# A change to a kernel

A Trainium2 kernel in raw Bass. Each change is traced through the code before it is run; then its result is given, and at the end why.

## The inputs

From the reference program:

~~~python
D_MODEL = 1024
BATCH = 1
SEQ = 256
DEPTH = 2
CHUNK = 64
N_MIXERS = 2
N_A = (DEPTH + 1) // 2
N_B = DEPTH // 2
NORM_EPS = 1e-6
MLA_HEADS = 8
QK_NOPE = 128
QK_ROPE = 64
QK_HEAD = QK_NOPE + QK_ROPE
V_HEAD = 128
Q_LORA = 384
KV_LORA = 256
ROPE_BASE = 10000.0
Q_BLOCK = 128
LRU_WIDTH = D_MODEL
LRU_HEADS = 8
LRU_BLOCK = LRU_WIDTH // LRU_HEADS
CONV_WIDTH = 4
LRU_C = 8.0
DENSE_FF = 2816
N_EXPERTS = 8
TOP_K = 2
EXPERT_FF = 3584
MAX_POS_OFFSET = 8192
kernel_name = "hybrid_mla_rglru_moe_stream_encoder"
~~~

The reference program's inputs, by name, type and shape:

~~~text
x: float32 [1, 256, 1024]
positions: int32 [1, 256]
norm_mix: float32 [2, 1024]
norm_ffn: float32 [2, 1024]
mla_w_in: float32 [1, 1024, 704]
mla_g_qa: float32 [1, 384]
mla_w_qb: float32 [1, 384, 1536]
mla_g_kva: float32 [1, 256]
mla_w_kvb: float32 [1, 256, 2048]
mla_g_qn: float32 [1, 192]
mla_g_kn: float32 [1, 192]
mla_w_o: float32 [1, 1024, 1024]
lru_w_in: float32 [1, 1024, 2048]
lru_b_in: float32 [1, 2048]
lru_conv_w: float32 [1, 4, 1024]
lru_conv_b: float32 [1, 1024]
lru_w_gate_a: float32 [1, 8, 128, 128]
lru_b_gate_a: float32 [1, 8, 128]
lru_w_gate_i: float32 [1, 8, 128, 128]
lru_b_gate_i: float32 [1, 8, 128]
lru_lambda: float32 [1, 1024]
lru_w_out: float32 [1, 1024, 1024]
lru_b_out: float32 [1, 1024]
ffn_w1: float32 [1, 1024, 2816]
ffn_w3: float32 [1, 1024, 2816]
ffn_w2: float32 [1, 2816, 1024]
moe_w_router: float32 [1, 1024, 8]
moe_b_router: float32 [1, 8]
moe_w1: float32 [1, 8, 1024, 3584]
moe_w3: float32 [1, 8, 1024, 3584]
moe_w2: float32 [1, 8, 3584, 1024]
~~~

## The kernel

This version passes the check below. Parts that the changes do not touch are left out, as marked.

~~~python
from contextlib import ExitStack
import numpy as np
import concourse.bass as bass
from concourse import mybir
ALU = mybir.AluOpType
ACT = mybir.ActivationFunctionType
AX = mybir.AxisListType
F32 = mybir.dt.float32
F32R = mybir.dt.float32r
I32 = mybir.dt.int32
U32 = mybir.dt.uint32
P = 128
BANK = 512
SBUF_BASE, SBUF_END = 16512, 229344
NORM_EPS = 1e-6
ROPE_BASE = 10000.0
UNIT = 2048
RAW_SLOTS = 14
ATT_SLOTS = 5
HI_SLOTS = 6
AHEAD = 5
MOE_AHEAD = 3
GROUP = 2
NEG = -1.0e30
MISS = 1000.0
# ... lines 26 to 31 left out
class Region:
    def __init__(self, nc, base, size):
        self.nc, self.base, self.at, self.end = nc, base, base, base + size
    def take(self, name, shape, dtype=F32):
        size = 4 * int(np.prod(shape[1:]))
        tensor = self.nc.alloc_sbuf_tensor_at(name, shape, dtype, offset=self.at)
        self.at += (size + 31) // 32 * 32
        assert self.at <= self.end, (name, self.at, self.end)
        return tensor
    def skip(self, size):
        part = Region(self.nc, self.at, size)
# ... lines 43 to 45 left out
class Chain:
    def __init__(self, engine, sem):
        self.engine, self.sem, self.count = engine, sem, 0
    def step(self, instruction):
        instruction.then_inc(self.sem, 1)
        self.count += 1
    def settle(self):
        self.engine.wait_ge(self.sem, self.count)
    def link(self, instruction):
        self.step(instruction)
        self.settle()
def encoder_trunk(nc, x, positions, norm_mix, norm_ffn, mla_w_in, mla_g_qa, mla_w_qb, mla_g_kva,
# ... lines 58 to 61 left out
    _, SEQ, D = x.shape
    TT = SEQ // P
    KD = D // P
# ... lines 65 to 68 left out
    NOPE = mla_w_kvb.shape[2] // HEADS - V_HEAD
# ... lines 70 to 75 left out
    LRU_HEADS, E = lru_w_gate_a.shape[1], moe_w1.shape[1]
# ... lines 77 to 102 left out
    LSTEPS = LRU_HEADS // 2
# ... lines 104 to 107 left out
    U_O = [add((0, rows_of(lru_w_out[0], 2 * s, 2))) for s in range(LSTEPS)]
# ... lines 109 to 131 left out
    N_BODY = len(body_units)
# ... lines 133 to 155 left out
    res = sbuf.take("residual", [P, TT, D])
    act_both = sbuf.take("act_both", [P, 2, KD * SEQ], F32R)
    act_hi, act_lo = act_both[:, 0, :], act_both[:, 1, :]
    mid = sbuf.skip(18432)
    raw_region = sbuf.skip(RAW_SLOTS * UNIT * 4)
    hi_region = sbuf.skip(HI_SLOTS * UNIT * 4)
# ... lines 162 to 167 left out
    ident = sbuf.take("ident", [P, P])
# ... lines 169 to 171 left out
    ones = sbuf.take("ones", [P, P])
    before = sbuf.take("before", [P, P])
    slot_ids = sbuf.take("slot_ids", [P, 2 * P])
    expert_ids = sbuf.take("expert_ids", [P, E])
    w_router = sbuf.take("w_router", [P, KD, E])
    b_router = sbuf.take("b_router", [P, E])
    sumsq = sbuf.take("sumsq", [P, 8])
    rstd = sbuf.take("rstd", [P, 8])
    minus_half = sbuf.take("minus_half", [P, 16])
    rank = sbuf.take("rank", [P, TT, E])
    gates = sbuf.take("gates", [P, TT, E, 2])
# ... lines 183 to 189 left out
    def over(base, size):
        return Region(nc, base, size)
# ... lines 192 to 211 left out
    homes = [m.at] + [raw_region.base + slot_of(N_PRE - RAW_SLOTS + s) * UNIT * 4 for s in range(KEPT)]
    xc, ra, iu, tm, ly_hi, ly_lo = [], [], [], [], [], []
    for s, home in enumerate(homes):
        m = over(home, UNIT * 4)
        for bufs, name in ((xc, "xb_conv"), (ra, "r_then_a"), (iu, "i_then_y"), (tm, "t_then_mult")):
            bufs.append(m.take(f"{name}{s}", [P, 2, SEQ]))
        ly_hi.append(over(home + 2048, 2048).take(f"lru_y_hi{s}", [P, 2, SEQ], F32R))
        ly_lo.append(over(home + 6144, 2048).take(f"lru_y_lo{s}", [P, 2, SEQ], F32R))
    a_squared = gate = xc
# ... lines 221 to 227 stand in the diff
    hT_hi = m.take("expert_hT_hi", [P, CHUNK], F32R)
    hT_lo = m.take("expert_hT_lo", [P, CHUNK], F32R)
    m = over(hi_region.base + MOE_AHEAD * UNIT * 4, (HI_SLOTS - MOE_AHEAD) * UNIT * 4)
    in_hi = m.take("expert_in_hi", [P, KD, GROUP * P], F32R)
# ... lines 232 to 237 stand in the diff
    hcat = far.take("hcat", [P, TT, CAT])
    lat_at = far.at
    lat_hi = far.take("latent_hi", [P, LAT, SEQ], F32R)
# ... lines 241 to 244 left out
    act_squares = over(far.at, 5120).take("act_key_squares", [P, KV_LORA + HEADS * NOPE])
    qT = far.take("qT_nope", [P, HEADS, SEQ])
    qrT = far.take("qT_rope", [P, HEADS, SEQ])
    squares = over(far.at, 5632).take("key_squares", [P, KV_LORA + 2 * ROPE + HEADS * NOPE])
# ... lines 249 to 282 left out
    with ctx:
        ps = ctx.enter_context(nc.psum_tensor("ps", [P, 8, BANK], F32))
        def sem(name):
            return ctx.enter_context(nc.semaphore(name))
# ... lines 287 to 289 left out
        unit_used = sem("unit_used")
# ... lines 291 to 297 left out
        sq_act, sq_dve = sem("sq_act"), sem("sq_dve")
        rstd_ready = sem("rstd_ready")
# ... lines 300 to 303 left out
        res_ready = sem("res_ready")
# ... lines 305 to 327 left out
        y_ready, y_hi_ready, y_lo_ready = sem("y_ready"), sem("y_hi_ready"), sem("y_lo_ready")
        lam_exp, lam_ready = sem("lam_exp"), sem("lam_ready")
        w_gained = sem("w_gained")
# ... lines 331 to 336 stand in the diff
        sel_ready, gathered, slots_picked = sem("sel_ready"), sem("gathered"), sem("slots_picked")
        in_hi_ready, in_lo_ready = sem("in_hi_ready"), sem("in_lo_ready")
        gate_col_ready, token_ready = sem("gate_col_ready"), sem("token_ready")
# ... lines 340 to 345 left out
        dve_own, pool_own, out_sem = sem("dve_own"), sem("pool_own"), sem("out_sem")
        R_PRE = 3 * 2 * TT
        block = ctx.enter_context(nc.Block())
        def experts(engine, body, prologue=None, last=None, extra=None):
# ... lines 350 to 365 left out
        def column(e):
            return slice(e, e + 1) if isinstance(e, int) else bass.ds(e, 1)
# ... lines 368 to 379 left out
        TURN_BANK = dict(zip(TURN_ORDER, (0, 1, 2, 3, 0, 1, 2, 3, 0, 4, 5, 1, 6, 7)))
# ... lines 381 to 384 left out
        def _(sp):
            sp.dma_start(rows[0:R_FFN, :], vectors[0][1]).then_inc(mix_landed, 16)
            for c in range(2):
                for i in range(TT):
                    at = slice(c * BANK, (c + 1) * BANK)
                    sp.dma_start(res[:, i, at], x[0, i * P:(i + 1) * P, at]).then_inc((x_landed, x2_landed)[c], 16)
            for g, parts in enumerate(units):
                if g <= N_ATT:
                    users = [u for u in range(g) if slot_of(u) == slot_of(g)]
                    if users:
                        sp.wait_ge(unit_used, users[-1] + 1)
# ... lines 396 to 403 left out
                else:
                    sp.wait_ge(unit_used, g - RAW_SLOTS + 1)
                for c0, src in parts:
                    n, w = src.shape[1], src.shape[2]
                    dst = raw[slot_of(g)][:, c0:c0 + n * w].rearrange("p (k n) -> p k n", k=n)
                    sp.dma_start(dst, src).then_inc(raw_landed[slot_of(g)], 16)
            def one_pass(base, d, e):
                one = slice(e, e + 1) if isinstance(e, int) else bass.ds(e, 1)
                w1, w3, w2 = (w[0, one] for w in (moe_w1, moe_w3, moe_w2))
                for u, (name, k0, n, c0, w) in enumerate(body_units):
                    src = {"w1": w1, "w3": w3, "w2": w2}[name][:, k0 * P:(k0 + n) * P, c0:c0 + w]
                    slot = slot_of(N_PRE + u)
                    dst = raw[slot][:, :].rearrange("p (k n) -> p k n", k=n)
                    if isinstance(base, int) and base + d * N_BODY + u < RAW_SLOTS:
                        sp.wait_ge(unit_used, min(N_PRE + u - RAW_SLOTS + KEPT + 1, N_PRE))
                    else:
                        sp.wait_ge(unit_used, base + (d * N_BODY + N_PRE + u - RAW_SLOTS + 1))
                    sp.dma_start(dst, src.rearrange("o (k p) n -> p (o k) n", p=P)).then_inc(raw_landed[slot], 16)
            def body(n, e, off):
                base = held(sp, n * N_BODY)
# ... lines 424 to 430 left out
        def _(pool):
            own = Chain(pool, pool_own)
            def power(dst, src, n, scale, bias, done):
                own.link(pool.tensor_scalar(dst, src, scale, bias, ALU.mult, ALU.add))
                pool.tensor_tensor(dst, dst, minus_half[:, 0:n], ALU.pow).then_inc(done, 1)
            def norm(i):
                pool.wait_ge(sq_act, i + 1)
                pool.wait_ge(sq_dve, i + 1)
# ... lines 439 to 441 left out
            pool.affine_select(out=ident[:], in_=ident[:], compare_op=ALU.not_equal, fill=1.0,
                               base=0, pattern=[[-1, P]], channel_multiplier=1).then_inc(const_ready, 1)
            for r, src in vectors[1:]:
                pool.dma_start(rows[r:r + src.shape[0], :], src).then_inc(vec_landed, 16)
# ... lines 446 to 450 left out
            pool.dma_start(w_router[:], moe_w_router[0].rearrange("(k p) e -> p k e", p=P)).then_inc(small_landed, 16)
# ... lines 452 to 459 left out
            own.step(pool.affine_select(out=before[:], in_=before[:], compare_op=ALU.is_gt, fill=0.0,
                                        base=0, pattern=[[1, P]], channel_multiplier=-1))
# ... lines 462 to 470 left out
            pool.memset(sumsq[:, 7:8], 0.0).then_inc(const_ready, 1)
# ... lines 472 to 474 left out
            pool.tensor_tensor(rstd[:, 2:6], rstd[:, 2:6], minus_half[:, 0:4], ALU.pow).then_inc(lat_rstd, 1)
            for half in range(2):
                pool.wait_ge(k_meaned, half + 1)
                at = rsh[:, 0, :].rearrange("p (i h) -> p i h", h=HEADS)[:, :, 4 * half:4 * half + 4]
                ms = ssh[:, 0, :].rearrange("p (i h) -> p i h", h=HEADS)[:, :, 4 * half:4 * half + 4]
                pool.tensor_tensor(at, ms, minus_half[:, 0:8].rearrange("p (i h) -> p i h", i=TT),
                                   ALU.pow).then_inc(head_rstd, 1)
            for j in range(PAIRS):
                pool.wait_ge(head_sq_act, HEADS + 2 * (j + 1))
                pool.wait_ge(head_sq, TT + 2 * (j + 1))
                at = rsh[:, 1, :].rearrange("p (i h) -> p i h", h=HEADS)[:, :, 2 * j:2 * j + 2]
                ms = ssh[:, 1, :].rearrange("p (i h) -> p i h", h=HEADS)[:, :, 2 * j:2 * j + 2]
# ... lines 487 to 494 stand in the diff
            pool.wait_ge(rows_stored, 16 * TT)
            pool.wait_ge(res_ready, R_PRE)
            for i in range(TT):
                pool.dma_start(out[0, i * P:(i + 1) * P, :], res[:, i, :]).then_inc(out_sem, 16)
# ... lines 499 to 546 left out
        def _(pe):
# ... lines 548 to 568 left out
            pe.transpose(ps[:, 0, 0:R_FFN], rows[0:R_FFN, :], ident[0:R_FFN, 0:R_FFN]).then_inc(rows_turned, 1)
            warm(6)
            def turn_norm(i):
                src = xn if i else res
# ... lines 573 to 585 left out
            def turn_latents(*chunks):
                for c in chunks:
                    bank, half = lat_place(c)
# ... lines 589 to 641 left out
            def turn(kind, p):
                bank = TURN_BANK[kind, p]
                for kk in range(1 if kind == "QR" else 2):
                    for i in range(TT):
                        if kind == "K":
                            src = kn[:, i, 2 * p + kk, :]
                        elif kind == "Q":
                            src = qn[:, i, 2 * p + kk, 0:NOPE]
                        else:
                            t, q = (kr, 2 * p + kk) if kind == "R" else (qr, p)
                            src = t[:, i, 2 * q:2 * q + 2, :].rearrange("p h d -> p (h d)")
# ... lines 653 to 709 left out
            def turn_probs(h):
# ... lines 711 to 715 left out
                for j in range(3):
                    ins = pe.transpose(ps[:, 4 + h % 2, j * P:(j + 1) * P], pr[h % 4][:, j * P:(j + 1) * P],
                                       ident[:])
                ins.then_inc(probs_turned, 1)
            def values(h):
# ... lines 721 to 724 left out
                    pe.wait_ge(kqT_dve, 6)
                    pe.wait_ge(kqT_act, 8)
                pe.matmul(ps[:, 6 + h % 2, 0:SEQ], vt[:, 0, h, :], prT[h % 2][:, 0:SEQ],
# ... lines 728 to 738 stand in the diff
                            ins.then_inc(unit_used if (i, c) == (TT - 1, 1) else sum_ready, 1)
                    return
                for kk in range(2):
                    for i in range(TT):
                        a = chunk_parts(kk, i)
                        for c in range(2):
                            ins = product(ps[:, 2 * i + c, :], a, cols_of(g, kk * D + c * BANK, BANK),
                                          first and kk == 0, False)
                ins.then_inc(unit_used, 1)
# ... lines 748 to 769 left out
            def ffn_up(g, s, which):
                use(g)
                for c in range(2):
                    bank = 4 + 2 * which + c
                    for k in range(KD):
# ... lines 775 to 777 left out
                        def whole():
                            return pe.matmul(ps[:, bank, :].rearrange("p (j t) -> p j t", j=2), w[0],
                                             act_both[:, :, k * SEQ:(k + 1) * SEQ], start=k == 0, stop=k == KD - 1)
# ... lines 781 to 785 left out
                ins.then_inc(unit_used, 1)
            def ffn_down(s):
                pe.wait_ge(f_lo_ready, s + 1)
                if s == 0:
                    pe.wait_ge(res_ready, 4)
# ... lines 791 to 807 left out
            def lru_in(g, bank, counted=True):
                use(g)
                for c in range(2):
                    for k in range(KD):
                        if g == U_X[0] and c == 0:
                            pe.wait_ge(act_lo_ready, 2 * KD + k + 1)
                        ins = product(ps[:, bank, c * SEQ:(c + 1) * SEQ],
# ... lines 815 to 824 stand in the diff
                pe.wait_ge(sig_ready, 4 * s)
                pe.wait_ge(xc_lo_ready, s + 1)
                for a in range(2):
# ... lines 828 to 832 left out
            def bias_rows():
                pe.wait_ge(res_ready, 8)
# ... lines 835 to 858 left out
            lru_gates(3, unit_used, 2)
# ... lines 860 to 864 left out
            bias_rows()
            lru_out(0)
            lru_out(1)
# ... lines 868 to 906 stand in the diff
                col = d * P
                first = n + d if isinstance(n, int) else None
                def split(u):
                    pe.wait_ge(lo_ready, u_base + (u0 + u + 1))
                def turn(t):
                    pe.wait_ge(h_ready, t_base + (t0 + t + 1))
                    if t == 0:
                        if first is None:
                            pe.wait_ge(token_ready, held(pe, n + 1))
                        else:
                            pe.wait_ge(token_ready, min(first + 2, E))
# ... lines 918 to 921 left out
                def pick_slots(e, c, number):
                    pe.wait_ge(sel_ready, held(pe, number * TT))
# ... lines 924 to 934 left out
                def up(table, t, first_bank):
                    c0, w = MCOLS[t]
                    for j in range(UPS[t]):
                        u = table[t, j]
                        split(u)
                        if t == 0 and table is M_W1:
                            if first is not None and first < GROUP:
# ... lines 942 to 945 left out
                        name, k0, nk, _, _ = body_units[u]
                        for k in range(nk):
                            kk = k0 + k
                            a = (in_hi[:, kk, col:col + P], in_lo[:, kk, col:col + P])
                            for b in range(w // BANK):
                                ins = product(ps[:, first_bank + b, :], a, cols_of(N_PRE + u, k * w + b * BANK, BANK),
                                              kk == 0, kk == KD - 1)
# ... lines 953 to 958 stand in the diff
                                pick_slots(first + 1, (first + 1) % GROUP, first + 2)
                        for turned in range(MSTEPS - 1):
                            if u == TURN_AT[turned]:
                                turn(turned)
                def down(t):
                    if t == 0 and not (isinstance(n, int) and n + d == 0):
                        pe.wait_ge(out_ready, h_base + h0)
                    for j in range(DOWNS[t]):
# ... lines 967 to 969 left out
                        last = kind == "last" and u == N_BODY - 1
# ... lines 971 to 977 left out
                        ins.then_inc(unit_used, 1)
# ... lines 979 to 1003 left out
        def _(act):
            split = [0]
            def hi(g):
# ... lines 1007 to 1009 left out
                if g >= HI_SLOTS:
                    act.wait_ge(unit_used, g - HI_SLOTS + 1)
                act.activation(w_hi[hi_slot(g)][:, 0:width[g]], raw[slot_of(g)][:, 0:width[g]],
                               ACT.Copy).then_inc(hi_ready, 1)
            def hi_piece(g, q):
                if q == 0:
# ... lines 1016 to 1018 left out
                    act.wait_ge(unit_used, g - HI_SLOTS + 1)
# ... lines 1020 to 1023 left out
            def norm_squares(i):
                if i == 0:
                    act.wait_ge(x_landed, 16 * TT)
                    act.wait_ge(x2_landed, 16 * TT)
                else:
                    act.wait_ge(res_ready, 4 * i - 2)
                act.activation(xn[:, 0, :], res[:, 0, :], ACT.Square, accum_out=sumsq[:, 0:1]).then_inc(sq_act, 1)
            def norm_apply(i):
                act.wait_ge(rstd_ready, i + 1)
                act.activation(xn[:, 0, :], res[:, 0, :], ACT.Copy, scale=rstd[:, 0:1]).then_inc(xn0_ready, 1)
            def norm_hi_block(i, gain, k):
                act.wait_ge(xn_turned, 4 * i + k // 2 + 1)
                act.activation(act_hi[:, k * SEQ:(k + 1) * SEQ], ps[:, 4 + k // 2, k % 2 * SEQ:(k % 2 + 1) * SEQ],
                               ACT.Copy, scale=cols[:, gain + k:gain + k + 1]).then_inc(act_hi_ready, 1)
# ... lines 1038 to 1062 left out
            def latent_hi(c, turned):
                act.wait_ge(lat_turned, turned)
                bank, half = lat_place(c)
# ... lines 1066 to 1074 left out
            act.activation(act_junk[:, 0:Q_LORA], hcat[:, 0, 0:Q_LORA], ACT.Square,
                           accum_out=sumsq[:, 2:3]).then_inc(cat_sq, 1)
            act.activation(act_squares[:, 0:KV_LORA], hcat[:, 0, Q_LORA:Q_LORA + KV_LORA], ACT.Square,
                           accum_out=sumsq[:, 4:5]).then_inc(cat_sq, 1)
# ... lines 1079 to 1083 left out
            def copy_keys(j):
                act.wait_ge(unit_used, U_KV[j] + 1)
                for c in range(2):
                    src = ps[:, 4 * j + c, :].rearrange("p (h d) -> p h d", h=2)
# ... lines 1088 to 1090 left out
            def copy_values(j):
                for c in range(2):
                    src = ps[:, 4 * j + c, :].rearrange("p (h d) -> p h d", h=2)
# ... lines 1094 to 1096 left out
            def key_squares(j):
                act.wait_ge(kv0_copied, 4 * j + 2)
                for h in range(4 * j, 4 * j + 4):
                    act.activation(act_squares[:, KV_LORA + h * NOPE:KV_LORA + (h + 1) * NOPE], kn[:, 0, h, :], ACT.Square,
                                   accum_out=ssh[:, 0, h:h + 1]).then_inc(head_sq_act, 1)
# ... lines 1102 to 1112 left out
            def query_squares(j):
                act.wait_ge(q_copied, 2 * j + 2)
                act.wait_ge(head_sq_act, HEADS + 2 * j)
                for h in range(2 * j, 2 * j + 2):
                    act.activation(act_junk[:, h % 2 * QK_HEAD:(h % 2 + 1) * QK_HEAD], qn[:, 0, h, :], ACT.Square,
                                   accum_out=ssh[:, 1, h:h + 1]).then_inc(head_sq_act, 1)
            def turned_copy(kind, p):
                act.wait_ge(kq_turned, TURN_ORDER.index((kind, p)) + 1)
                src = ps[:, TURN_BANK[kind, p], :].rearrange("p (a t) -> p a t", a=2)
# ... lines 1122 to 1156 left out
            def exps(h):
# ... lines 1158 to 1160 left out
                for i in range(TT):
                    at = slice(i * P, i * P + (i + 1) * P)
                    act.activation(pr[h % 4][:, at], ps[:, (h + 2) % 4, at], ACT.Exp, bias=smax[:, h, i:i + 1],
                                   scale=rsh[:, 1, i * HEADS + h:i * HEADS + h + 1],
                                   accum_out=ssum[:, h, i:i + 1]).then_inc(exp_ready, 1)
# ... lines 1166 to 1215 left out
            def x_work(s):
                act.wait_ge(unit_used, U_X[s] + 1)
# ... lines 1218 to 1223 left out
            def conv_hi(s):
                act.wait_ge(conv_ready, 2 * (s + 1))
                act.activation(lc_hi[:], xc[s][:], ACT.Copy).then_inc(xc_hi_ready, 1)
            def sigmoids(s):
                if s < LSTEPS - 1:
                    act.wait_ge(gates_done, s + 1)
                else:
                    act.wait_ge(unit_used, U_G[0] + 1)
# ... lines 1232 to 1247 left out
            def gelu(s):
                act.wait_ge(unit_used, U_G[s] + 1)
# ... lines 1250 to 1253 left out
            def out_hi(s):
                act.wait_ge(y_ready, s + 1)
                act.activation(ly_hi[s][:], iu[s][:], ACT.Copy).then_inc(y_hi_ready, 1)
# ... lines 1257 to 1276 left out
            hi(U_O[1])
            for s in range(LSTEPS):
# ... lines 1279 to 1282 left out
            hi(U_O[2])
            out_hi(0)
            out_hi(1)
            gelu(3)
            out_hi(2)
            hi(U_O[3])
# ... lines 1289 to 1307 stand in the diff
                    act.activation(in_hi[:, 4 * b:4 * (b + 1), c * P:(c + 1) * P],
                                   ps[:, 2 + b, :].rearrange("p (k t) -> p k t", k=4), ACT.Copy).then_inc(in_hi_ready, 1)
            def take_in():
                per = BANK // (GROUP * P)
                for b in range(IN_BANKS):
                    act.wait_ge(gathered, b + 1)
                    act.activation(in_hi[:, per * b:per * (b + 1), :], ps[:, b, :].rearrange("p (k t) -> p k t", k=per),
                                   ACT.Copy).then_inc(in_hi_ready, 1)
            def one_pass(bases, d, l_base, kind):
                u_base, t_base, v_base, h_base, n = bases
                u0, t0, v0, h0 = d * N_BODY + N_PRE, d * MSTEPS, d * TURNS, d * 2
                first = n + d if isinstance(n, int) else None
                def hi_of(u):
# ... lines 1321 to 1323 left out
                    act.wait_ge(unit_used, u_base + (u0 + u - MOE_AHEAD + 1))
                    act.activation(w_hi[hi_slot(N_PRE + u)][:], raw[slot][:], ACT.Copy).then_inc(hi_ready, 1)
                def silu(t):
                    w = MCOLS[t][1]
                    act.wait_ge(unit_used, u_base + (u0 + M_W1[t, UPS[t] - 1] + 1))
                    act.activation(e_h[:, 0:w], ps[:, 0:w // BANK, :].rearrange("p b n -> p (b n)"),
                                   ACT.Silu).then_inc(silu_ready, 1)
                def turned(t):
                    for b in range(MCOLS[t][1] // BANK):
                        act.wait_ge(h_turned, v_base + (v0 + 2 * t + b + 1))
                        act.activation(hT_hi[:, b * BANK:(b + 1) * BANK], ps[:, 6 + b, :], ACT.Copy).then_inc(hT_hi_ready, 1)
# ... lines 1335 to 1353 left out
                if kind != "last":
                    act.wait_ge(unit_used, u_base + (u0 + N_BODY))
# ... lines 1356 to 1358 left out
                for b in range(2):
                    if kind == "last":
                        act.wait_ge(*((half_summed, 1), (unit_used, u_base + (u0 + N_BODY)))[b])
# ... lines 1362 to 1376 left out
        def _(dve):
# ... lines 1378 to 1395 left out
            def norm_scale(i):
                if i == 0:
                    dve.wait_ge(x_landed, 16 * TT)
                    dve.wait_ge(x2_landed, 16 * TT)
                else:
                    dve.wait_ge(res_ready, 4 * i)
                dve.tensor_tensor_reduce(xn[:, 1, :], res[:, 1, :], res[:, 1, :], 1.0, 0.0, ALU.mult, ALU.add,
                                         sumsq[:, 1:2]).then_inc(sq_dve, 1)
# ... lines 1404 to 1458 left out
            def latent_lo(n):
                c = LAT_ORDER[n]
                bank, half = lat_place(c)
# ... lines 1462 to 1510 left out
            def copy_keys(j):
                dve.wait_ge(unit_used, U_KV[j] + 1)
                for c in range(2):
                    src = ps[:, 4 * j + 2 + c, :].rearrange("p (h d) -> p h d", h=2)
# ... lines 1515 to 1517 left out
            def copy_values(j):
                for c in range(2):
                    src = ps[:, 4 * j + 2 + c, :].rearrange("p (h d) -> p h d", h=2)
# ... lines 1521 to 1561 left out
            def turned_copy(kind, p):
                dve.wait_ge(kq_turned, TURN_ORDER.index((kind, p)) + 1)
                src = ps[:, TURN_BANK[kind, p], :].rearrange("p (a t) -> p a t", a=2)
# ... lines 1565 to 1629 left out
            def add_residual(last_unit, n):
                for i in range(TT):
                    for c in range(2):
                        if (i, c) == (TT - 1, 1):
                            dve.wait_ge(unit_used, last_unit + 1)
# ... lines 1635 to 1637 left out
                        dve.tensor_tensor(res[:, i, at], res[:, i, at], ps[:, 2 * i + c, :], ALU.add).then_inc(res_ready, 1)
# ... lines 1639 to 1649 left out
            def sum_a(s):
                dve.wait_ge(unit_used, U_F1[s] + 1)
                fold(f_h[s % 2], 4).then_inc(f_a_summed, 1)
            def f_mult(s):
                h = f_h[s % 2][:]
                dve.wait_ge(unit_used, U_F3[s] + 1)
# ... lines 1656 to 1686 left out
            own.step(dve.tensor_scalar(decay[:, 0, :], d[:], -8.0, None, ALU.mult))
# ... lines 1688 to 1694 left out
                    lo(U_F1[s] + AHEAD + 2)
            add_residual(U_F2[FSTEPS - 1], 1)
            norm_scale(2)
# ... lines 1698 to 1703 stand in the diff
                for c in range(2):
                    h = 2 * s + c
                    def tap(j):
                        return cols[:, R_CW + j * KD + h:R_CW + j * KD + h + 1]
                    own.step(dve.tensor_scalar(xc[s][:, c, :], xpad[:, c, 0:SEQ], tap(0), cols[:, R_CB + h:R_CB + h + 1],
                                               ALU.mult, ALU.add))
                own.settle()
                for j in range(1, 4):
                    for c in range(2):
# ... lines 1713 to 1716 left out
                        ins.then_inc(conv_ready, 1) if j == 3 else own.step(ins)
# ... lines 1718 to 1771 left out
            lo(U_O[2])
            out_lo(1)
            gate_out(3)
            out_lo(2)
            lo(U_O[3])
            out_lo(3)
# ... lines 1778 to 1801 stand in the diff
                own.step(dve.max(top[:, i, :], logits[:, i, :]))
            own.settle()
            for i in range(TT):
                own.step(dve.max_index(ridx[:, i, :], top[:, i, :], logits[:, i, :]))
            dve.tensor_tensor(diff[:, :, 0:1], top[:, :, 1:2], top[:, :, 0:1], ALU.subtract).then_inc(top_ready, 1)
            own.settle()
            own.link(dve.tensor_copy(idx_f[:], ridx[:]))
# ... lines 1809 to 1828 stand in the diff
                for i in range(TT):
                    dve.tensor_scalar(sel[:, i, c * P:(c + 1) * P], slot_ids[:, off:off + P], rank[:, i, column(e)], None,
                                      ALU.is_equal).then_inc(sel_ready, 1)
# ... lines 1832 to 1846 left out
            def take_in():
                per = BANK // (GROUP * P)
                for b in range(IN_BANKS):
                    dve.wait_ge(in_hi_ready, b + 1)
                    at = slice(per * b, per * (b + 1))
                    dve.tensor_tensor(in_lo[:, at, :], ps[:, b, :].rearrange("p (k t) -> p k t", k=per),
                                      in_hi[:, at, :].bitcast(F32), ALU.subtract).then_inc(in_lo_ready, 1)
            def one_pass(bases, d, e, off, kind):
                u_base, t_base, v_base, h_base, n = bases
                u0, t0, v0, h0 = d * N_BODY + N_PRE, d * MSTEPS, d * TURNS, d * 2
                first = n + d if isinstance(n, int) else None
# ... lines 1858 to 1862 left out
                def mult(t):
                    w = MCOLS[t][1]
                    dve.wait_ge(unit_used, u_base + (u0 + M_W3[t, UPS[t] - 1] + 1))
# ... lines 1866 to 1882 left out
                for u in range(MOE_AHEAD, N_BODY):
# ... lines 1884 to 1887 left out
                    if done == M_W3[0, UPS[0] - 1]:
# ... lines 1889 to 1891 left out
                        elif first is not None and first + 1 < E:
                            take_slots(first + 2, (first + 1) % GROUP, first)
# ... lines 1894 to 1899 left out
                if first is not None and GROUP <= first + 1 < E:
                    take_rows(2 * (first + 1), (first + 1) % GROUP)
                if kind in ("mid", "next"):
                    for u in range(MOE_AHEAD - 1):
                        lo_of(N_BODY + u)
# ... lines 1905 to 1914 stand in the diff
                own.settle()
                dve.tensor_copy(top_experts[:], key_at[:]).then_inc(keys_sorted, 1)
            def group(n, e, off, kind):
# ... lines 1918 to 1920 left out
            experts(dve, lambda n, e, off: group(n, e, off, "next"), first_tokens,
                    lambda n, e, off: group(n, e, off, "last"),
# ... lines 1923 to 1943 left out
~~~

## The check

Each version is built for the chip and then run in the instruction-level simulator with its race detector on. The run must end, and the outputs must be finite and agree with the reference within bounds. A version can fail by a data race, a semaphore race, a deadlock, NaN or inf, wrong values, a read of memory that it has not written, or a refusal by the build. The simulator fills memory that was never written with NaN and refuses most reads of bytes that still belong to an earlier tile.

## Change 1, to the kernel above

~~~diff
--- before.py
+++ after.py
@@ -221,7 +221,8 @@
     m = over(mid.base, 18432)
     rx = m.take("router_x", [P, TT, D])
     rxT = m.take("router_xT", [P, KD, SEQ])
-    rsm = [m.take(f"router_small{i}", [P, TT, 8]) for i in range(10)]
+    rsm = [m.take(f"router_small{i}", [P, TT + (i == 6), 8]) for i in range(10)]
+    logits_T = m.take("logits_T", [P, SEQ])
     ridx = m.take("router_idx", [P, TT, 8], U32)
     m = over(mid.base, 18432)
     e_h = m.take("expert_h", [P, CHUNK])
@@ -232,6 +233,7 @@
     in_lo = m.take("expert_in_lo", [P, KD, GROUP * P], F32R)
     sel = m.take("select", [P, TT, GROUP * P], F32R)
     fetched_x = m.take("fetched_rows", [P, D])
+    row_squares = [over(hi_region.base + (MOE_AHEAD + i) * UNIT * 4, 4 * D).take(f"row_squares{i}", [P, D]) for i in range(TT)]
     m = over(mid.base + 18432 - 4096, 4096)
     y_out = m.take("expert_out", [P, D])
     far = over(raw_region.base + ATT_SLOTS * UNIT * 4, (RAW_SLOTS - ATT_SLOTS) * UNIT * 4)
@@ -331,6 +333,7 @@
         gain_rows, rx_ready, rx_turned, rxT_ready = (
             sem("gain_rows"), sem("rx_ready"), sem("rx_turned"), sem("rxT_ready"))
         tok_hi_ready, tok_lo_ready = sem("tok_hi_ready"), sem("tok_lo_ready")
+        logits_summed, logits_copied, gates_set = sem("logits_summed"), sem("logits_copied"), sem("gates_set")
         logits_ready, top_ready, top_exp, mask_ready, ranks_ready, routed = (
             sem("logits_ready"), sem("top_ready"), sem("top_exp"), sem("mask_ready"),
             sem("ranks_ready"), sem("routed"))
@@ -487,8 +490,11 @@
                 own.link(pool.tensor_scalar(at, ms, 1.0, QK_HEAD * NORM_EPS, ALU.mult, ALU.add))
                 pool.tensor_tensor(at, at, minus_half[:, 0:4].rearrange("p (i h) -> p i h", i=TT),
                                    ALU.pow).then_inc(q_rstd, 1)
-            for i in range(1, 4):
+            for i in range(1, 3):
                 norm(i)
+            for i, squared in enumerate((sq_act, sq_dve)):
+                pool.wait_ge(squared, 4)
+                power(rstd[:, i:i + 1], sumsq[:, i:i + 1], 1, 1.0 / D, NORM_EPS, rstd_ready)
             pool.wait_ge(rx_ready, 2 * TT)
             for i in range(TT):
                 pool.dma_start(normed[i * P:(i + 1) * P, :], rx[:, i, :]).then_inc(rows_stored, 16)
@@ -728,11 +734,13 @@
                           start=True, stop=False)
                 pe.matmul(ps[:, 6 + h % 2, P:SEQ], vt[:, 1, h, :], prT[h % 2][:, SEQ:3 * P],
                           start=False, stop=True).then_inc(pv_ready, 1)
-            def into_residual(g, chunk_parts, first, last):
+            def into_residual(g, chunk_parts, first, last, ahead=None):
                 use(g)
                 if last:
                     for i in range(TT):
                         for c in range(2):
+                            if ahead and (i, c) == (TT - 1, 1):
+                                ahead()
                             for kk in range(2):
                                 ins = product(ps[:, 2 * i + c, :], chunk_parts(kk, i),
                                               cols_of(g, kk * D + c * BANK, BANK), first and kk == 0, kk == 1)
@@ -815,10 +823,19 @@
                                       cols_of(g, k * 256 + c * P, P), tokens(k), k == 0, k == KD - 1)
                 if counted:
                     ins.then_inc(unit_used, 1)
+            def turn_rows(i, c):
+                pe.wait_ge(res_ready, R_PRE - 2 * TT + 2 * i + c + 1)
+                for k in range(4):
+                    ins = pe.transpose(ps[:, 2 * i + c, k * P:(k + 1) * P], res[:, i, c * BANK + k * P:c * BANK + (k + 1) * P],
+                                       ident[:])
+                ins.then_inc(rx_turned, 1)
+            def first_rows():
+                turn_rows(0, 0)
+                turn_rows(0, 1)
             def lru_out(s):
                 pe.wait_ge(y_lo_ready, s + 1)
                 into_residual(U_O[s], lambda kk, i: (ly_hi[s][:, kk, i * P:(i + 1) * P], ly_lo[s][:, kk, i * P:(i + 1) * P]),
-                              False, s == LSTEPS - 1)
+                              False, s == LSTEPS - 1, first_rows)
             def lru_gates(s, done, count):
                 if s == 0:
                     use(U_GA)
@@ -868,39 +885,62 @@
             gain_row_blocks()
             lru_out(2)
             lru_out(3)
-            pe.wait_ge(res_ready, R_PRE)
-            for b in range(KD // 2):
-                for kk in range(2):
-                    for i in range(TT):
-                        ins = pe.transpose(ps[:, b, kk * SEQ + i * P:kk * SEQ + (i + 1) * P],
-                                           res[:, i, (2 * b + kk) * P:(2 * b + kk + 1) * P], ident[:])
-                ins.then_inc(rx_turned, 1)
+            def expert_logits(i):
+                for k in range(KD):
+                    pe.wait_ge(rxT_ready, 2 * i + k // 4 + 1)
+                    ins = pe.matmul(ps[0:E, 7, (1 + i) * P:(2 + i) * P], w_router[:, k, :], rxT[:, k, i * P:(i + 1) * P],
+                                    start=k == 0, stop=k == KD - 1)
+                ins.then_inc(logits_summed, 1)
+            def turn_logits(i):
+                pe.wait_ge(logits_copied, i + 1)
+                pe.transpose(ps[:, 7, (4 + i) * E:(5 + i) * E], logits_T[0:E, i * P:(i + 1) * P],
+                             ident[0:E, 0:E]).then_inc(logits_ready, 1)
+            def keep_warm(n):
+                for _ in range(n):
+                    pe.transpose(ps[:, 7, 3 * P:4 * P], ident[:], ident[:])
+            turn_rows(1, 0)
             pe.wait_ge(w_gained, KD)
-            for i in range(TT):
-                for k in range(KD):
-                    pe.wait_ge(rxT_ready, k // 2 + 1)
-                    ins = pe.matmul(ps[:, 6, i * E:(i + 1) * E], rxT[:, k, i * P:(i + 1) * P], w_router[:, k, :],
-                                    start=k == 0, stop=k == KD - 1)
-            ins.then_inc(logits_ready, 1)
+            expert_logits(0)
+            turn_rows(1, 1)
+            turn_logits(0)
+            expert_logits(1)
+            turn_logits(1)
+            keep_warm(14)
             chosen = rsm[6]
             pe.wait_ge(mask_ready, 1)
-            pe.matmul(ps[:, 7, 0:E], before[:], chosen[:, 0, :], start=True, stop=True)
-            pe.matmul(ps[:, 7, E:2 * E], ones[:], chosen[:, 0, :], start=True, stop=False)
-            pe.matmul(ps[:, 7, E:2 * E], before[:], chosen[:, 1, :], start=False, stop=True)
-            pe.matmul(ps[:, 7, 2 * E:3 * E], ones[:], chosen[:, 0, :], start=True, stop=False)
-            pe.matmul(ps[:, 7, 2 * E:3 * E], ones[:], chosen[:, 1, :], start=False,
-                      stop=True).then_inc(ranks_ready, 1)
+            pe.matmul(ps[:, 7, 0:3 * E].rearrange("p (n e) -> p n e", e=E), before[:], chosen[:], start=True, stop=False)
+            pe.matmul(ps[:, 7, E:3 * E].rearrange("p (n e) -> p n e", e=E), ones[:],
+                      chosen[:, 0, :].unsqueeze(1).to_broadcast([P, 2, E]), start=False, stop=False)
+            pe.matmul(ps[:, 7, 2 * E:3 * E], ones[:], chosen[:, 1, :], start=False, stop=True).then_inc(ranks_ready, 1)
+            keep_warm(12)
             def gather():
-                pe.wait_ge(sel_ready, GROUP * TT)
                 per = BANK // (GROUP * P)
-                for k in range(KD):
-                    for j, src in enumerate((act_hi, act_lo)):
-                        for i in range(TT):
-                            ins = pe.matmul(ps[:, k // per, k % per * GROUP * P:(k % per + 1) * GROUP * P],
-                                            src[:, i * D + k * P:i * D + (k + 1) * P], sel[:, i, :],
-                                            start=j == 0 and i == 0, stop=j == 1 and i == TT - 1)
+                def term(part, i, k, first=False, last=False):
+                    return pe.matmul(ps[:, k // per, k % per * GROUP * P:(k % per + 1) * GROUP * P],
+                                     part[:, i * D + k * P:i * D + (k + 1) * P], sel[:, i, :],
+                                     start=first and k % per == 0, stop=last and k % per == per - 1)
+                def whole(k, ins):
                     if k % per == per - 1:
                         ins.then_inc(gathered, 1)
+                half = range(KD // 2)
+                pe.wait_ge(sel_ready, GROUP)
+                pe.wait_ge(tok_hi_ready, 1)
+                pe.wait_ge(tok_lo_ready, 1)
+                for k in half:
+                    term(act_hi, 0, k, first=True)
+                    term(act_lo, 0, k)
+                pe.wait_ge(sel_ready, GROUP * TT)
+                pe.wait_ge(tok_hi_ready, TT)
+                for k in half:
+                    term(act_hi, 1, k)
+                pe.wait_ge(tok_lo_ready, TT)
+                for k in half:
+                    whole(k, term(act_lo, 1, k, last=True))
+                for k in range(KD // 2, KD):
+                    term(act_hi, 0, k, first=True)
+                    term(act_lo, 0, k)
+                    term(act_hi, 1, k)
+                    whole(k, term(act_lo, 1, k, last=True))
             def one_pass(bases, d, e, kind):
                 u_base, t_base, v_base, h_base, n = bases
                 u0, t0, v0, h0 = d * N_BODY + N_PRE, d * MSTEPS, d * TURNS, d * 2
@@ -953,6 +993,7 @@
                         ins.then_inc(unit_used, 1)
                         if u == M_W3[0, UPS[0] - 1]:
                             if first == 0:
+                                pe.wait_ge(gates_set, 1)
                                 for c in range(GROUP):
                                     pick_slots(c, c, GROUP)
                             elif first is not None and first + 1 < E:
@@ -1289,19 +1330,28 @@
             out_hi(3)
             for g in range(MOE_AHEAD):
                 hi(N_PRE + g)
-            norm_squares(3)
-            act.wait_ge(sq_act, 4)
-            act.wait_ge(sq_dve, 4)
-            for b in range(KD // 2):
-                act.wait_ge(rx_turned, b + 1)
-                act.activation(rxT[:, 2 * b:2 * b + 2, :], ps[:, b, :].rearrange("p (k t) -> p k t", k=2),
-                               ACT.Copy).then_inc(rxT_ready, 1)
+            act.wait_ge(res_ready, R_PRE - 2)
+            act.wait_ge(unit_used, U_O[1] + 1)
+            act.activation(row_squares[0][:], res[:, 0, :], ACT.Square, accum_out=sumsq[:, 0:1]).then_inc(sq_act, 1)
+            def rows_T(i, c):
+                act.wait_ge(rx_turned, 2 * i + c + 1)
+                act.activation(rxT[:, 4 * c:4 * (c + 1), i * P:(i + 1) * P],
+                               ps[:, 2 * i + c, :].rearrange("p (k t) -> p k t", k=4), ACT.Copy).then_inc(rxT_ready, 1)
+            def copy_logits(i):
+                act.wait_ge(logits_summed, i + 1)
+                act.activation(logits_T[0:E, i * P:(i + 1) * P], ps[0:E, 7, (1 + i) * P:(2 + i) * P],
+                               ACT.Copy).then_inc(logits_copied, 1)
+            rows_T(0, 0)
+            rows_T(0, 1)
+            rows_T(1, 0)
+            copy_logits(0)
+            rows_T(1, 1)
+            copy_logits(1)
             for i in range(TT):
                 act.wait_ge(rx_ready, 2 * (i + 1))
                 act.activation(act_hi[:, i * D:(i + 1) * D], rx[:, i, :], ACT.Copy).then_inc(tok_hi_ready, 1)
             act.wait_ge(top_ready, 1)
             act.activation(rsm[3][:, :, 0:1], rsm[2][:, :, 0:1], ACT.Exp).then_inc(top_exp, 1)
-            act.wait_ge(routed, 1)
             def take_rows(count, c):
                 for b in range(2):
                     act.wait_ge(in_turned, held(act, count + (b + 1)))
@@ -1698,6 +1748,7 @@
             norm_apply(2)
             norm_lo(2, R_MIX + KD)
             lo(U_F1[FSTEPS - 1] + AHEAD + 2)
+            own.step(dve.memset(rsm[6][:, TT, :], 0.0))
             own.link(dve.memset(xpad[:, :, 0:3], 0.0))
             def conv(s):
                 dve.wait_ge(xb_ready, 2 * (s + 1))
@@ -1778,24 +1829,26 @@
             for g in range(MOE_AHEAD):
                 lo(N_PRE + g)
             add_residual(U_O[LSTEPS - 1], 2)
-            norm_scale(3)
-            dve.wait_ge(rstd_ready, 4)
+            dve.wait_ge(res_ready, R_PRE)
+            dve.tensor_tensor_reduce(row_squares[1][:], res[:, 1, :], res[:, 1, :], 1.0, 0.0, ALU.mult, ALU.add,
+                                     sumsq[:, 1:2]).then_inc(sq_dve, 1)
             dve.wait_ge(gain_rows, 1)
             for i in range(TT):
+                dve.wait_ge(rstd_ready, 4 + i)
                 for c in range(2):
                     at = slice(c * BANK, (c + 1) * BANK)
                     dve.scalar_tensor_tensor(out=rx[:, i, at], in0=res[:, i, at], scalar=rstd[:, i:i + 1],
                                              in1=ps[:, 4 + c, :], op0=ALU.mult, op1=ALU.mult).then_inc(rx_ready, 1)
-            for i in range(TT):
+            def token_lo(i):
                 dve.wait_ge(tok_hi_ready, i + 1)
                 at = slice(i * D, (i + 1) * D)
                 dve.tensor_tensor(act_lo[:, at], rx[:, i, :], act_hi[:, at].bitcast(F32),
                                   ALU.subtract).then_inc(tok_lo_ready, 1)
             logits, top, diff, ediff, first, second, chosen, weight, idx_f, tmp = rsm
             shape = [P, TT, E]
-            dve.wait_ge(logits_ready, 1)
+            dve.wait_ge(logits_ready, TT)
             for i in range(TT):
-                own.step(dve.scalar_tensor_tensor(out=logits[:, i, :], in0=ps[:, 6, i * E:(i + 1) * E],
+                own.step(dve.scalar_tensor_tensor(out=logits[:, i, :], in0=ps[:, 7, (4 + i) * E:(5 + i) * E],
                                                   scalar=rstd[:, i:i + 1], in1=b_router[:], op0=ALU.mult, op1=ALU.add))
             own.settle()
             for i in range(TT):
@@ -1809,20 +1862,25 @@
             ids = expert_ids[:].unsqueeze(1).to_broadcast(shape)
             own.step(dve.tensor_tensor(first[:], ids, idx_f[:, :, 0:1].to_broadcast(shape), ALU.is_equal))
             own.link(dve.tensor_tensor(second[:], ids, idx_f[:, :, 1:2].to_broadcast(shape), ALU.is_equal))
-            dve.tensor_tensor(chosen[:], first[:], second[:], ALU.add).then_inc(mask_ready, 1)
+            dve.tensor_tensor(chosen[:, 0:TT], first[:], second[:], ALU.add).then_inc(mask_ready, 1)
+            token_lo(0)
+            dve.wait_ge(ranks_ready, 1)
+            own.link(dve.tensor_scalar(tmp[:], ps[:, 7, 0:TT * E].rearrange("p (i e) -> p i e", e=E), MISS, None, ALU.add))
+            own.link(dve.tensor_tensor(tmp[:], tmp[:], chosen[:, 0:TT], ALU.mult))
+            own.step(dve.tensor_scalar(rank[:], tmp[:], -MISS, None, ALU.add))
+            own.settle()
+            for i in range(TT):
+                for c in range(GROUP):
+                    dve.tensor_scalar(sel[:, i, c * P:(c + 1) * P], slot_ids[:, 0:P], rank[:, i, column(c)], None,
+                                      ALU.is_equal).then_inc(sel_ready, 1)
+            token_lo(1)
             dve.wait_ge(top_exp, 1)
             own.link(dve.tensor_scalar(weight[:, :, 0:1], ediff[:, :, 0:1], 1.0, None, ALU.add))
             own.link(dve.reciprocal(weight[:, :, 0:1], weight[:, :, 0:1]))
             own.link(dve.tensor_tensor(weight[:, :, 1:2], weight[:, :, 0:1], ediff[:, :, 0:1], ALU.mult))
             own.step(dve.tensor_tensor(first[:], first[:], weight[:, :, 0:1].to_broadcast(shape), ALU.mult))
             own.link(dve.tensor_tensor(second[:], second[:], weight[:, :, 1:2].to_broadcast(shape), ALU.mult))
-            own.step(dve.tensor_tensor(gates[:, :, :, 0], first[:], second[:], ALU.add))
-            dve.wait_ge(ranks_ready, 1)
-            own.link(dve.tensor_scalar(tmp[:], ps[:, 7, 0:TT * E].rearrange("p (i e) -> p i e", e=E), MISS, None, ALU.add))
-            own.link(dve.tensor_tensor(tmp[:], tmp[:], chosen[:], ALU.mult))
-            own.step(dve.tensor_scalar(rank[:], tmp[:], -MISS, None, ALU.add))
-            own.settle()
-            dve.wait_ge(tok_lo_ready, 2)
+            dve.tensor_tensor(gates[:, :, :, 0], first[:], second[:], ALU.add).then_inc(gates_set, 1)
             dve.scalar_tensor_tensor(out=keys[:], in0=ps[:, 7, 2 * E:3 * E], scalar=float(E), in1=expert_ids[:],
                                      op0=ALU.mult, op1=ALU.add).then_inc(routed, 1)
             def select(e, c, off):
@@ -1905,10 +1963,8 @@
                 if kind in ("mid", "next"):
                     lo_of(N_BODY + MOE_AHEAD - 1)
             def first_tokens():
+                take_in()
                 dve.wait_ge(routed, 1)
-                for c in range(GROUP):
-                    select(c, c, 0)
-                take_in()
                 own.link(dve.max(keys_down[:], keys[:]))
                 own.step(dve.max_index(key_at[:], keys_down[:], keys[:]))
                 own.step(dve.tensor_copy(top_keys[:], keys_down[:]))
~~~

### Trace

1. The hunks in order.
   - Buffers: `rsm[6]` grows to [P,3,8]. `logits_T` [P,256] is added in `mid`. `row_squares[0..1]` are placed over hi-region units 3 and 4.
   - Semaphores: `logits_summed`, `logits_copied`, `gates_set`.
   - Pool: `norm(3)` becomes two one-column `power` calls.
   - PE: `into_residual` gets `ahead`. `turn_rows` writes banks 0..3. Logits go to bank 7 columns 128:384 on partitions 0:8, then are turned into bank 7 columns 32:48. Dummy transposes go to bank 7 columns 384:512. The rank matmuls are fused and `gather` is reordered. `gates_set` is waited on before `pick_slots`.
   - ACT: squares, `rows_T` and `copy_logits` are added; the `routed` wait is removed.
   - DVE: a memset of `rsm[6]` row 2, its own square sum, `sel` written early, `token_lo` split, gates written later, and `take_in` before the `routed` wait.

2. Space in `mid`, which is 18432 bytes. `rx` is 2·1024·4 = 8192 and `rxT` is 8·256·4 = 8192, giving 16384. Nine `rsm` of 64 and one of 96 give 17056. `logits_T` takes it to 18080 and `ridx` to 18144, so it fits. The spare row of `rsm[6]` lies at 16832..16864. Could an LRU buffer overwrite it between the memset and the matmul? The LRU layout (lines 192 to 211) is left out; `rx` and `rxT` end at 16384 and do not touch it.

3. `row_squares`. `row_squares[0]`, in unit 3, is bytes 24576..28672 of the hi region and unit 4 starts at 32768. MoE hi slots 0..2 are clear of both. ACT waits `unit_used, U_O[1] + 1` before writing unit 3, and DVE waits `res_ready, R_PRE` before unit 4, which implies every U_O unit is done. That wait is the right one if U_O[1] is the last user of slot 3; the `hi_slot` body is not printed. `in_hi` and `in_lo` land on these bytes later, after `gathered`.

4. Residual counts. R_PRE = 3·2·2 = 12. `turn_rows(0,0)` waits 9, (0,1) 10, (1,0) 11 and (1,1) 12. `first_rows` runs before the (1,1) products, but only needs sums (0,0) and (0,1), each already signalled on `sum_ready`. No cycle arises there. Banks 0 and 1 have been read by DVE when `res_ready` reaches 9 and 10. ACT reads `res[:, 0, :]` at 10, when both halves of row block 0 are done.

5. Is `rxT` written too early, now that it precedes the end of `lru_out(3)`? `homes` puts only s = 0 in `mid`; the other homes are in raw slots. PE has finished `lru_out(0)` before `rx_turned` reaches 1, and matmuls complete in program order. The wait on `y_lo_ready` 4 covers the earlier LRU steps.

6. Norm statistics. `sq_act` and `sq_dve` reach 3 from norms 0..2, then 4. Each `power` adds one to `rstd_ready`: 4, then 5. DVE waits `rstd_ready, 4 + i`, so it gets the matching column.

7. PE and ACT handshake. PE turns (1,0), then `expert_logits(0)` on `rxT_ready` 1 and 2, then turns (1,1), then waits `logits_copied` 1. ACT does (0,0), (0,1), (1,0), `copy_logits(0)`, (1,1), `copy_logits(1)`. `expert_logits(1)` waits `rxT_ready` 3 and 4. Every wait has an increment ahead of it. Bank 7 stays exclusive up to this point, because `turn_logits(i)` waits for each copy.

8. Accumulation bits. The rank matmul starts over columns 0:24 and the two later ones add onto set bits: columns 0:8 get before·c0, 8:16 get before·c1 + ones·c0, 16:24 get ones·c0 + ones·c1. The third block of `chosen` is zero, as intended. In `gather`, `start` falls on even k only; it clears the whole bank, so odd k's first term overwrites clear bits. Each of the eight blocks receives four terms, and `gathered` fires on odd k.

9. Gather's inputs. `sel_ready` 2 means both groups for i = 0, since i is the outer loop; 4 means all. `tok_hi_ready` and `tok_lo_ready` are waited at 1, then 2. These are correct.

10. The removed `routed` wait. `keys` reads bank 7 columns 16:24 after `gates_set`. Does a later PE write overtake it? DVE still waits `routed` in `first_tokens` before the body's `lo_of` and `mult`, and PE needs `lo_ready` for the later body units before `pick_slots`. The `pick_slots` target bank is left out. Gates are guarded by `gates_set`. ACT's `take_in` waits `gathered`.

11. Now `keep_warm(14)`. Directly after `turn_logits(1)` increments `logits_ready` to 2, PE runs 14 times `pe.transpose(ps[:, 7, 3 * P:4 * P], ident[:], ident[:])`, with no wait between. The same increment releases `dve.wait_ge(logits_ready, TT)`, after which DVE reads `in0=ps[:, 7, (4 + i) * E:(5 + i) * E]`, columns 32:48 of bank 7 on all 128 partitions. PE is writing columns 384:512 of that bank on all four quadrants. Does any semaphore separate them? PE next waits only at `mask_ready`, after all 14 transposes.

12. Columns are disjoint, so no value is overwritten. The Trainium skill's PSUM page, however, states that a TensorE write beside a VectorE access to one bank × quadrant collides even at disjoint columns, and that colliding reads mostly return wrong data. The guard has to go by bank × quadrant, and here there is none.

13. `keep_warm(12)` repeats the pattern. `ranks_ready` releases DVE's read of `ps[:, 7, 0:TT * E]` and later of columns 16:24, while PE writes 384:512 with nothing between. At `rx_turned` and `gathered` PE hands over whole banks: each closes a bank.

14. Weighing. Counts, aliasing, accumulation and handshakes close on printed lines, apart from the unprinted LRU layout, `hi_slot` body and `pick_slots` bank. The unordered access is PE's dummy transposes in bank 7 against DVE's logits read, met first at `keep_warm(14)`. If only byte overlap is judged, the version would pass. By the bank rule, a PSUM bank conflict is forecast.

Verdict before the run: it fails with a data race (chance of passing: 46 in 100).

### Result

The version failed with a data race.

~~~text
PsumBankConflict: PSUM bank conflict (core 0): DVE READ(ps) and the earlier PE WRITE(ps) both use PSUM bank 7, partitions 0-31, and nothing orders them: the earlier instruction is PE instruction #2088 and engine DVE is only synchronized with PE instructions through #2074.
Prior Instruction I-3951 :  PE Matmult out=[dt.float32@ps_set+3968:[[4096, 128], [1, 128]]] in=[dt.float32@ident_85_set:[[128, 128], [1, 128]], dt.float32@ident_85_set:[[128, 128], [1, 128]]] start_tensor_calc=True stop_tensor_calc=True is_transpose=True tile_size=(128, 128) tile_position=(0, 0) 
Current Instruction I-12637 : DVE TensorScalarPtr wait:S[logits_ready]>=2 out=[dt.float32@router_small0_162_set:[[16, 128], [1, 8]]] in=[dt.float32@ps_set+3616:[[4096, 128], [1, 8]], dt.float32@rstd_101_set:[[8, 128], [1, 1]], dt.float32@b_router_99_set:[[8, 128], [1, 8]]] op0=AluOpType.mult reverse0=False op1=AluOpType.add reverse1=False apply_transpose=False is_tensor_scalar_addr=False is_scalar_tensor_tensor=True is_tensor_tensor_scan=False negate_second_output=False  update:S[dve_own]++1
~~~

## Trying a fix

Steps 11 to 13 found this: `ps_set+3968` is bank 7 column 384, `ps_set+3616` column 32, and PE #2088 lies 14 past #2074, the fourteen of `keep_warm(14)`. Bank 6, which the old logits used and this change vacates, keeps both `keep_warm` calls clear without delaying DVE.

~~~diff
--- before.py
+++ after.py
@@ -898,5 +898,5 @@
             def keep_warm(n):
                 for _ in range(n):
-                    pe.transpose(ps[:, 7, 3 * P:4 * P], ident[:], ident[:])
+                    pe.transpose(ps[:, 6, 3 * P:4 * P], ident[:], ident[:])
             turn_rows(1, 0)
             pe.wait_ge(w_gained, KD)
~~~

DVE's logits, rank and key reads keep bank 7 while the dummy transposes write bank 6. PE has by then waited for `res_ready` 12 and `logits_copied` 2, which should put earlier DVE and ACT reads of bank 6 behind it; later printed uses there begin with PE writes. Counts and space are unchanged. The remaining risks are faults the first one hid: the spare row of `rsm[6]` under unprinted LRU buffers, and the bank of `pick_slots`. Chance of passing: 83 in 100.

The patched version passed the check.

The run confirms that the patched version passes in the simulator; it was not run on a chip. The patch cures the fault: the dummy transposes stay, no wait is added and nothing of the change is given up. The one edited line serves both `keep_warm` calls, so no other printed place needs mending. That earlier accesses to bank 6 had ended rests partly on left-out lines, as the forecast's "should" allows.

## Why change 1 failed

The deciding rule comes from the Trainium skill's PSUM page: two engines in one bank and quadrant need an order, whatever the columns. Before the change, PE had no instruction between `logits_ready` and its wait on `mask_ready`, and the printed lines show none between `ranks_ready` and the wait on `sel_ready` in `gather`, whose call is left out. By the page, an overlap on a chip raises `PSUM_COLLISION` and mostly spoils the read; this kernel's overlap was not run there.

The trace in hindsight. Steps 11 and 12 decided it and hold.

The result settles step 14's doubt, "If only byte overlap is judged, the version would pass": the checker judges by bank.

Step 13's second case, `keep_warm(12)` beside DVE's read of `ps[:, 7, 0:TT * E]`, is a fault of the same kind that the first run did not reach. The patched version lacks it, because both calls share the changed line.

Steps 2 (the LRU layout), 3 (`hi_slot`), 5 (the region behind `homes`) and 10 (the `pick_slots` bank) rested partly on left-out lines. The patched version shows no fault there in the simulator.

To carry over. When PE writes are added after an increment that hands a PSUM bank to another engine, check that no access of that engine to the same bank and quadrant is left unordered with them. Another bank, another quadrant or a wait separates them; other columns of the same bank and quadrant do not.
